# A change to a kernel

A Trainium2 kernel in raw Bass. Each change is traced through the code before it is run; then its result is given, and at the end why.

## The inputs

From the reference program:

~~~python
D_MODEL = 1024
BATCH = 1
SEQ = 512
DEPTH = 2
GRID_W = 64
CTX_LEN = 256
N_MIXERS = 2
N_FNET_LAYERS = (DEPTH + 1) // 2
N_RWKV_LAYERS = DEPTH // 2
N_VRES_LAYERS = N_RWKV_LAYERS - 1
FNET_GROUPS = 4
FNET_GROUP_DIM = D_MODEL // FNET_GROUPS
HEAD_SIZE = 64
N_HEADS = D_MODEL // HEAD_SIZE
D_DECAY_LORA = 64
D_AAA_LORA = 64
D_MV_LORA = 32
D_GATE_LORA = 128
N_DIRS = 2
N_EXPERTS = 16
D_EXPERT = 1024
CAPACITY_FACTOR = 2
NORM_EPS = 1e-6
LNX_EPS = 64e-5
HEAD_DIM = 64
N_GROUP_HEADS = 4
GROUP_WIDTH = N_GROUP_HEADS * HEAD_DIM
MIX_WIDTH = 4 * GROUP_WIDTH
MLA_Q_RANK = 256
MLA_KV_RANK = 128
MLA_NOPE = 64
MLA_ROPE = 32
MLA_V = 64
SWA_KV_HEADS = 2
SWA_WINDOW = 128
IDX_HEADS = 8
IDX_DIM = 32
DSA_TOPK = 256
FOX_HEADS = 4
D_FF = 4 * D_MODEL
ROPE_THETA = 10000.0
Q_BLOCK = 128
EPS = 1e-6
IN_WIDTH = sum(IN_SPLITS)
_drawn_inputs = setup_inputs
def setup_inputs(seed=0):
    out = dict(first_inputs(seed))
    for name, value in second_inputs(seed + 1).items():
        if name != "x":
            out[name + "_2"] = value
    return out
def setup_inputs(seed=0):
    import zlib
    import numpy as np
    out = dict(_drawn_inputs(seed))
    spreads = {}
    factors = {'ada_b': 3.033,
     'fnet_bo': 7.535,
     'rw_w1': 3.38,
     'rw_w2': 3.361,
     'rw_lnx_b': 8.0,
     'mla_q_norm_2': 8.0,
     'mla_kv_norm_2': 5.794,
     'swa_sinks_2': 8.0,
     'fox_b_f_2': 3.88}
    for name, (base, spread) in spreads.items():
        noise = np.random.default_rng([zlib.crc32(name.encode()), seed]).standard_normal(out[name].shape)
        drawn = base * np.exp(spread * noise) if base else spread * noise
        out[name] = __import__('jax').numpy.asarray(drawn.astype(out[name].dtype))
    for name, factor in factors.items():
        out[name] = (out[name] * factor).astype(out[name].dtype)
    return out
~~~

## The kernel

This version passes the check below. Parts that the changes do not touch are left out, as marked.

~~~python
import concourse.bass as bass
from concourse import mybir
from contextlib import ExitStack, contextmanager
import math
import numpy as np
D = 1024
KT = D // 128
NX, NC = 512, 256
NE = 16
CAPX, CAPC = 2 * NX // NE, 2 * NC // NE
FILL = CAPX + CAPC
HALF = 512
RING = 3
ADA_SLABS, FNET_SLABS, EXPERT_SLABS, RWKV_SLABS, LAYER_SLABS = 24, 4, 6, 10, 24
SLABS = ADA_SLABS + FNET_SLABS + 2 * NE * EXPERT_SLABS + RWKV_SLABS + 2 * LAYER_SLABS
WORK = 24 * 1024 + 256 + NX
LORA_SLAB = ADA_SLABS + FNET_SLABS + NE * EXPERT_SLABS + 7
CH, GC = 64, 4
# ... lines 19 to 41 left out
for _name, _w in [("cos64", 512), ("sin64", 512), ("cos32", 512), ("sin32", 512), ("rot64", 128), ("rot32", 128),
                  ("causal", 896), ("window", 896), ("upto", 896)]:
    TAB2[_name] = (_n, _n + _w)
# ... lines 45 to 52 stand in the diff
}
class Tally:
# ... lines 55 to 57 left out
    def at(self, more=0):
        v = self.n + more
# ... lines 60 to 65 stand in the diff
    def __init__(self, eng, K):
        self.eng, self.K = eng, K
        self.t = {k: Tally() for k in ("slab", "filled", "fed", "asked", "answered", "afilled", "masked", "weighted", "normalised")}
        self.bank, self.abank, self.width = 0, 0, 8
    def add(self, name):
        self.t[name].n += 1
        return 1
    def next(self, name):
        self.t[name].n += 1
        return self.t[name].at()
    def first_bank(self):
        self.bank = 0
        return self.t["filled"].at()
    def reuses(self):
        return self.bank >= self.width
    def reused(self):
        return self.t["filled"].at(1 - self.width)
    def next_bank(self):
        self.bank += 1
        return self.K.banks[(self.bank - 1) % self.width]
    def split_banks(self):
        self.bank, self.abank, self.width = 0, 0, 4
# ... lines 88 to 97 left out
        i, per = self.pair
# ... lines 99 to 104 left out
        for i, per in turn.loops:
# ... lines 106 to 111 left out
    def loop(self, name, turns):
        first = {k: t.n for k, t in self.t.items()}
        with self.eng.Fori(0, turns) as i:
            for k, t in self.t.items():
                t.loops.append((i, PER[name].get(k, 0)))
            yield i
            for k, t in self.t.items():
                t.loops.pop()
                got = t.n - first[k]
                if got and got != PER[name].get(k, 0):
                    self.K.wrong.add((name, k, got))
                if got:
                    t.n = first[k] + PER[name].get(k, 0) * turns
def build(nc, slabs_d, vecs_d, tabs1_d, tabs2_d, aux_d, x_d, ctx_d, out_d, spill_d):
# ... lines 126 to 130 left out
    with stack:
        def sb(name, shape):
            return stack.enter_context(nc.sbuf_tensor(name, shape, f32))
        def sem(name):
            return stack.enter_context(nc.semaphore(name))
        ring = [sb(f"ring{s}", [128, KT, HALF]) for s in range(RING)]
        resx, resc = sb("resx", [128, KT, NX]), sb("resc", [128, KT, NC])
        hx, hc = sb("hx", [128, KT, NX]), sb("hc", [128, KT, NC])
        vecs, tabs1 = sb("vecs_sb", [128, NVEC]), sb("tabs1_sb", [128, NTAB1])
        mod = sb("mod", [128, 2, 6, KT, 2])
        cell = sb("cell", [1, 1])[:, :]
        work = sb("work", [128, WORK])
# ... lines 143 to 148 stand in the diff
            wrong = set()
            banks = P
        K.ring = ring
        def vec(name):
            return vecs[:, VEC[name][0]:VEC[name][1]]
        def tab(name):
            return tabs1[:, TAB1[name][0]:TAB1[name][1]]
        def cut(whole, at, *shape):
            n = math.prod(shape)
            v = whole[:, at:at + n]
            if len(shape) == 2:
                v = v.rearrange("p (a b) -> p a b", a=shape[0])
            if len(shape) == 3:
                v = v.rearrange("p (a b c) -> p a b c", a=shape[0], b=shape[1])
            return v
        def flat(t):
            return t[:, :, :].rearrange("p a b -> p (a b)")
        ident, ones, headones = tab("ident"), tab("ones"), tab("headones")
# ... lines 167 to 181 left out
        htok = cut(work, 0, 6, D)
        o = 6 * D
        aff_wide, o = cut(work, o, 6, NE + 2), o + 6 * (NE + 2)
# ... lines 185 to 209 stand in the diff
        Vx, o = cut(work, o, KT, NX), o + KT * NX
        Kc, o = cut(work, o, KT, NC), o + KT * NC
# ... lines 212 to 218 left out
        NT, MT, QB, QK, BK, AM = ([] for _ in range(6))
# ... lines 220 to 242 left out
        T = MT
# ... lines 244 to 255 left out
        eye2 = tab("eye2")
# ... lines 257 to 322 left out
        PAIR_ACT += [(n_, d_, b_) for d_, b_, _ in UNITS for n_ in ("BK", "At")]
        PAIR_ACT += [("MV", d_, b_) for d_, b_, _ in UNITS]
        PAIR_ACT += [("T", d_, l_, b_) for l_ in range(1, 6) for d_, b_, _ in UNITS]
# ... lines 326 to 331 stand in the diff
        def _(sp):
            sp.dma_start(vecs[:, :], vecs_d).then_inc(tables_loaded, 16)
# ... lines 334 to 349 stand in the diff
            t = me.t
            def mm(out, lhsT, rhs, k, n):
                return pe.matmul(out, lhsT, rhs, start=(k == 0), stop=(k == n - 1))
            def square_sums(parts):
                pe.wait_ge(fed, me.next("fed"))
                pe.wait_ge(drained, me.first_bank())
                for sq, n, w in parts:
                    if me.reuses():
                        pe.wait_ge(drained, me.reused())
# ... lines 359 to 362 left out
            def transposed(parts):
                if me.reuses():
                    pe.wait_ge(drained, me.reused())
# ... lines 366 to 424 left out
            for f in range(KT):
                g, half = f // 2, f % 2
                for seg, tiles in ((0, range(0, 4)), (1, range(4, 6))):
                    if me.reuses():
                        pe.wait_ge(drained, me.reused())
                    b = me.next_bank()
                    n = 0
                    for part in range(2):
                        for j, tt in enumerate(tiles):
                            at = g * 512 + part * 256 + half * 128
# ... lines 435 to 441 left out
            pe.drain().then_inc(slab_used, 2)
            pe.wait_ge(fed, me.next("fed"))
            pe.wait_ge(drained, me.first_bank())
            for _ in range(2):
# ... lines 446 to 452 stand in the diff
                pe.wait_ge(drained, me.first_bank())
                def htile(k, tt):
                    return hx[:, k, tt * 128:(tt + 1) * 128] if tt < 4 else hc[:, k, (tt - 4) * 128:(tt - 3) * 128]
                if me.reuses():
                    pe.wait_ge(drained, me.reused())
# ... lines 458 to 470 left out
                if me.reuses():
                    pe.wait_ge(drained, me.reused())
                b = me.next_bank()
                for tt in range(tiles):
                    m = pe.transpose(b[:, tt * NE:(tt + 1) * NE], slot[0:NE, tt * 128:(tt + 1) * 128], ident[0:NE, 0:NE])
# ... lines 476 to 560 stand in the diff
            lora = me.next_slab()
            for j, what, mt, ns in W_MIX:
                segs = [(256, NX)] if what in "rg" else [(256, NX), (0, NC)]
                for half in range(ns):
                    if what in "wag":
                        w, first = lora, 128 * "wag".index(what)
                    else:
                        pe.wait_ge(slab_loaded[me.slot()], me.landed())
                        w, first = me.next_slab(), 0
                    pe.wait_ge(drained, me.first_bank())
# ... lines 571 to 581 left out
                    if what not in "wav":
                        pe.drain().then_inc(slab_used, 1)
            pe.wait_ge(slab_loaded[me.slot()], me.landed())
# ... lines 585 to 587 left out
            two = (slice(0, 64), slice(64, 128))
            def heads2(out, lhsT, rhs, k=0, n=1):
                for r in two:
# ... lines 591 to 599 stand in the diff
                for _ in range(n):
                    mm(K.banks[me.bank % me.width][:, :], headones, HG, 0, 1)
            def head_sums(x):
                pe.wait_ge(drained, me.reused())
                mm(me.next_bank()[:, :], headones, x, 0, 1).then_inc(filled, me.add("filled"))
            with me.loop("pair", KT) as i:
                me.pair = (i, {"dve": PER["pair"]["filled"], "act": PER["pair"]["afilled"]})
                pe.wait_ge(fed, me.next("fed"))
                pe.wait_ge(drained, me.first_bank())
                me.split_banks()
                for a, n in ((0, NC), (NC, NX)):
                    mm(me.next_bank()[:, 0:n], headones, ksq[:, a:a + n], 0, 1).then_inc(filled, me.add("filled"))
                for d in range(2):
                    rows = two[d]
# ... lines 614 to 776 left out
            with me.loop("layer", 2):
# ... lines 778 to 838 left out
                    mm(b[:, :], tab2(f"rot{d}"), tile(tl, j), 0, 1).then_inc(filled, me.add("filled"))
# ... lines 840 to 862 left out
                            mm(b[:, 0:k1 - k0], tile(qt, qj)[rows, q], tile(kt_, kj)[rows, k0:k1], 0, 1).then_inc(filled, me.add("filled"))
# ... lines 864 to 897 left out
                for half in range(2):
                    banks = [me.next_bank() for _ in range(4)]
                    for kg in range(4):
# ... lines 901 to 907 left out
                        pe.drain().then_inc(slab_used, 1)
            square_sums([(sq2, KT, NX)])
        @block.scalar
        def _(act):
            me = Side(act, K)
            t = me.t
            def root(x):
                act.wait_ge(asked, me.next("asked"))
                act.activation(x, x, ACT.Sqrt)
                act.drain().then_inc(answered, me.add("answered"))
            act.wait_ge(tables_loaded, 64)
            act.wait_ge(fed, 1)
            act.activation(cs[:, :, 0:2], vec("c").rearrange("p (k j) -> p k j", j=2), ACT.Silu)
            act.drain().then_inc(answered, me.add("answered"))
# ... lines 922 to 940 stand in the diff
            act.dma_start(spill_d, rxf).then_inc(spilled, 16)
            for what, dst in (("w", HW), ("g", HG)):
                act.wait_ge(asked, me.next("asked"))
# ... lines 944 to 948 left out
                act.drain().then_inc(answered, me.add("answered"))
# ... lines 950 to 1034 left out
        def _(v):
            me = Side(v, K)
            t = me.t
            def pass_on():
                v.memset(cell, 0.0)
            def tt(out, a, b, op):
                v.tensor_tensor(out, a, b, op)
            def ts(out, a, s1, op0, s2=None, op1=None):
                if op1 is None:
                    v.tensor_scalar(out, a, s1, None, op0)
                else:
                    v.tensor_scalar(out, a, s1, s2, op0, op1)
            def stt(out, a, s, b, op0, op1):
                v.scalar_tensor_tensor(out, a, s, b, op0, op1)
            def bc(x, *shape):
                return x.to_broadcast(list(shape))
# ... lines 1051 to 1130 left out
            for f in range(KT):
                for res, h, n, j in (segx, segc):
                    v.wait_ge(filled, me.next("filled"))
                    b = me.next_bank()
                    ts(tmp[:, 0:n], b[:, 0:n], vec("fnet_bo")[:, f:f + 1], ALU.add, mod[:, 0, 2, f, j:j + 1], ALU.mult)
                    v.drain().then_inc(drained, 1)
                    tt(res[:, f, :], res[:, f, :], tmp[:, 0:n], ALU.add)
# ... lines 1138 to 1144 stand in the diff
                v.drain().then_inc(fed, me.add("fed"))
                me.first_bank()
# ... lines 1147 to 1154 left out
                v.drain().then_inc(asked, me.add("asked"))
                v.wait_ge(answered, me.next("answered"))
# ... lines 1157 to 1179 left out
                for a, n, cap, first in ((0, NX, CAPX, 0.0), (NX, NC, CAPC, float(CAPX)))[:1 + ctx]:
                    part = left[0:NE, a:a + n]
# ... lines 1182 to 1198 left out
                v.tensor_copy(stok[:, 0:tiles, 0:NE], b[:, 0:tiles * NE].rearrange("p (t e) -> p t e", e=NE))
                v.drain().then_inc(drained, 1)
                v.memset(aff_wide[:, :, NE:NE + 2], 0.0)
# ... lines 1202 to 1293 stand in the diff
            hxg = hx[:, :, :].rearrange("p k (r c) -> p k r c", c=64)
# ... lines 1295 to 1771 left out
def shape_tables():
# ... lines 1773 to 1795 left out
        half = d // 2
# ... lines 1797 to 1822 left out
    first = np.zeros((128, 4096))
# ... lines 1824 to 1826 left out
def lay_out(i):
# ... lines 1828 to 1830 left out
    slabs = np.zeros((SLABS, 128, 4096), f)
    n = 0
    def add(w):
        nonlocal n
        k, cols = w.shape
        for c in range(0, cols, 512):
            part = w[:, c:c + 512]
# ... lines 1838 to 1851 stand in the diff
    n += 2
# ... lines 1853 to 1865 left out
    cols = [np.arange(e - s, e) for s, e in zip(sizes, ends)]
    (acq, ackv, akr, bq, bk, bv, cq, ck, cv, cqi, cki, cw, dq, dk, dv, df) = cols
    swap = np.concatenate([np.arange(64 * h, 64 * h + 64) for h in (0, 2, 1, 3)])
    order = np.concatenate([acq, ackv, bq[swap], bk, cq, ck, cqi, dq, dk, np.tile(akr, 4), np.tile(cki, 4), bv, cv, dv, cw, df])
# ... lines 1870 to 1916 left out
~~~

## The check

Each version is built for the chip and then run in the instruction-level simulator with its race detector on. The run must end, and the outputs must be finite and agree with the reference within bounds. A version can fail by a data race, a semaphore race, a deadlock, NaN or inf, wrong values, a read of memory that it has not written, or a refusal by the build. The simulator fills memory that was never written with NaN and refuses most reads of bytes that still belong to an earlier tile.

## Change 1, to the kernel above

~~~diff
--- before.py
+++ after.py
@@ -45,8 +45,8 @@
     _n += _w
 NTAB2 = _n
 PER = {
-    "expert_ctx": dict(slab=12, filled=32, fed=7, asked=4, answered=4),
-    "expert": dict(slab=12, filled=24, fed=7, asked=4, answered=4),
+    "expert_ctx": dict(slab=12, fed=1),
+    "expert": dict(slab=12, fed=1),
     "pair": dict(slab=0, filled=95, fed=27, asked=4, answered=4, afilled=62, masked=36),
     "layer": dict(slab=24, filled=271, fed=10, asked=22, answered=21, afilled=64, weighted=16, normalised=16),
     "ada": dict(slab=3, filled=3, fed=0, asked=0, answered=0),
@@ -60,6 +60,37 @@
         for i, per in self.loops:
             v = i * per + v
         return v
+EX_PE = {
+    True: ["xs0", "xs1", "xsc", "putx", "putc", "g0", "u0", "g1", "T0", "u1", "T1", "d0", "d1",
+           "sx0", "sx1", "sx2", "sx3", "sc0", "sx4", "sx5", "sx6", "sx7", "sc1"],
+    False: ["xs0", "xs1", "putx", "g0", "u0", "g1", "T0", "u1", "T1", "d0", "d1"] + [f"sx{_f}" for _f in range(8)],
+}
+EX_DVE = {
+    True: ["xs0", "xs1", "xsc", "putx", "putc", "hid0", "hid1", "ys0", "ys1",
+           "sx0", "sx1", "sx2", "sx3", "sc0", "sx4", "sx5", "sx6", "sx7", "sc1"],
+    False: ["xs0", "xs1", "putx", "hid0", "hid1", "ys0", "ys1"] + [f"sx{_f}" for _f in range(8)],
+}
+EX_ACT = ["g0", "g1", "T0", "T1"]
+EX_BANK = {
+    True: {
+        "xs0": (0, "dve", "sx3", 1), "xs1": (1, "dve", "sc0", 1), "xsc": (2, "dve", "sc0", 1),
+        "putx": (3, "dve", "sc1", 1), "putc": (4, "dve", "sx5", 1),
+        "g0x": (5, "dve", "sx6", 1), "g0c": (6, "dve", "sx7", 1), "u0x": (7, "dve", "sc1", 1), "u0c": (0, "dve", "xs0", 0),
+        "g1x": (1, "dve", "xs1", 0), "g1c": (2, "dve", "xsc", 0), "T0x": (3, "dve", "putx", 0), "T0c": (4, "dve", "putc", 0),
+        "u1x": (5, "act", "g0", 0), "u1c": (6, "act", "g0", 0), "d0x": (7, "dve", "hid0", 0), "d0c": (0, "dve", "hid0", 0),
+        "T1x": (1, "act", "g1", 0), "T1c": (2, "act", "g1", 0), "d1x": (3, "act", "T0", 0), "d1c": (4, "act", "T0", 0),
+        "sx0": (5, "dve", "hid1", 0), "sx1": (6, "dve", "hid1", 0), "sx2": (7, "dve", "ys0", 0), "sx3": (0, "dve", "ys0", 0),
+        "sc0a": (1, "act", "T1", 0), "sc0b": (2, "act", "T1", 0), "sx4": (3, "dve", "ys1", 0), "sx5": (4, "dve", "ys1", 0),
+        "sx6": (5, "dve", "sx0", 0), "sx7": (6, "dve", "sx1", 0), "sc1a": (7, "dve", "sx2", 0), "sc1b": (3, "dve", "sx4", 0),
+    },
+    False: {
+        "xs0": (0, "dve", "ys0", 1), "xs1": (1, "act", "T1", 1), "putx": (2, "dve", "ys1", 1),
+        "g0x": (3, "dve", "sx5", 1), "u0x": (4, "dve", "sx6", 1), "g1x": (5, "dve", "sx7", 1), "T0x": (6, "dve", "sx3", 1),
+        "u1x": (7, "dve", "sx4", 1), "d0x": (0, "dve", "xs0", 0), "T1x": (1, "dve", "xs1", 0), "d1x": (2, "dve", "putx", 0),
+        "sx0": (3, "act", "g0", 0), "sx1": (4, "dve", "hid0", 0), "sx2": (5, "act", "g1", 0), "sx3": (6, "act", "T0", 0),
+        "sx4": (7, "dve", "hid1", 0), "sx5": (3, "dve", "sx0", 0), "sx6": (4, "dve", "sx1", 0), "sx7": (5, "dve", "sx2", 0),
+    },
+}
 def place_in(order, name):
     return order.index(name) + 1
 class Side:
@@ -143,6 +174,7 @@
         P = [stack.enter_context(nc.psum_tensor(f"bank{i}", [128, 512], f32)) for i in range(8)]
         slab_loaded = [sem(f"slab_loaded{s}") for s in range(RING)]
         filled_act, drained_act, masked, spilled, pe_steps, weighted, normalised = (sem(n) for n in ("filled_act", "drained_act", "masked", "spilled", "pe_steps", "weighted", "normalised"))
+        ex_filled, ex_drained, ex_drained_act = (sem(n) for n in ("ex_filled", "ex_drained", "ex_drained_act"))
         slab_used, filled, drained, fed, mix_used = (sem(n) for n in ("slab_used", "filled", "drained", "fed", "mix_used"))
         asked, answered, tables_loaded, aux_loaded, stored = (sem(n) for n in ("asked", "answered", "tables_loaded", "aux_loaded", "stored"))
         class K:
@@ -185,25 +217,26 @@
         stok, o = cut(work, o, 6, NE + 2), o + 6 * (NE + 2)
         aff = aff_wide[:, :, 0:NE]
         amax, o = cut(work, o, 6), o + 6
-        affe, o = cut(work, o, 2, 6), o + 12
         affT, o = cut(work, o, 768), o + 768
         left, o = cut(work, o, 768), o + 768
         slot, o = cut(work, o, 768), o + 768
         top8, o = cut(work, o, 8), o + 8
         pickx, o = cut(work, o, 4, 2 * CAPX), o + 8 * CAPX
         pickc, o = cut(work, o, 2, 2 * CAPC), o + 4 * CAPC
-        xtok, o = cut(work, o, D), o + D
-        ctok, o = cut(work, o, D // 2), o + D // 2
-        eselx, o = cut(work, o, 2 * CAPX), o + 2 * CAPX
-        eselc, o = cut(work, o, 2 * CAPC), o + 2 * CAPC
-        xsT, o = [cut(work, o + j * KT * 96, KT, 96) for j in range(2)], o + 2 * KT * 96
-        hid, o = [cut(work, o + j * KT * 96, KT, 96) for j in range(2)], o + 2 * KT * 96
-        gact, o = cut(work, o, 4, 96), o + 4 * 96
+        wpickx, o = cut(work, o, 4, 2 * CAPX), o + 8 * CAPX
+        wpickc, o = cut(work, o, 2, 2 * CAPC), o + 4 * CAPC
+        xsTx, o = cut(work, o, KT, 2 * CAPX), o + KT * 2 * CAPX
+        xsTc, o = cut(work, o, KT, 2 * CAPC), o + KT * 2 * CAPC
+        gactx, o = cut(work, o, 2, HALF), o + 2 * HALF
+        gactc, o = cut(work, o, 2, HALF // 2), o + HALF
+        hidx, o = cut(work, o, HALF), o + HALF
+        hidc, o = cut(work, o, HALF // 2), o + HALF // 2
+        hidTx, o = cut(work, o, KT, 2 * CAPX), o + KT * 2 * CAPX
+        hidTc, o = cut(work, o, KT, 2 * CAPC), o + KT * 2 * CAPC
         putx, o = cut(work, o, NX), o + NX
         putc, o = cut(work, o, NC), o + NC
-        gate, o = cut(work, o, 2), o + 2
         ysx, o = cut(work, o, D), o + D
-        ysc, o = cut(work, o, D), o + D
+        ysc, o = cut(work, o, 2, HALF // 2), o + HALF
         ones768, o = cut(work, o, 768), o + 768
         Rx, o = cut(work, 0, KT + 1, NX), (KT + 1) * NX
         Kx, o = cut(work, o, KT, NX), o + KT * NX
@@ -326,6 +359,18 @@
         PAIR_ACT += [("WU", d_, b_) for d_, b_, _ in UNITS]
         def mask_no(d, l, b):
             return 6 * l + 3 * d + b + 1
+        def ex_count(order, l, i, name, first=0):
+            per = {c: len(order[c]) if isinstance(order, dict) else len(order) for c in (True, False)}
+            names = order[l == 0] if isinstance(order, dict) else order
+            return i * per[l == 0] + (first + (NE // 2 * per[True] if l else 0) + place_in(names, name))
+        def ex_pe(l, i, name):
+            return ex_count(EX_PE, l, i, name)
+        def ex_dve(l, i, name):
+            return ex_count(EX_DVE, l, i, name, len(EX_DVE[True]))
+        def ex_act(l, i, name):
+            return ex_count(EX_ACT, l, i, name)
+        def ex_bank(l, name):
+            return P[EX_BANK[l == 0][name][0]]
         W_MIX = [(1, "w", 1, 1), (4, "a", 1, 1), (5, "g", 1, 1), (0, "r", 4, 2), (2, "k", 4, 2), (3, "v", 4, 2)]
         block = stack.enter_context(nc.Block())
         @block.sync
@@ -334,16 +379,39 @@
             sp.dma_start(tabs1[:, :], tabs1_d).then_inc(tables_loaded, 16)
             sp.dma_start(resx[:, :, :], x_d.rearrange("(k p) t -> p k t", p=128)).then_inc(tables_loaded, 16)
             sp.dma_start(resc[:, :, :], ctx_d.rearrange("(k p) t -> p k t", p=128)).then_inc(tables_loaded, 16)
-            for s in range(RING):
-                sp.dma_start(flat(ring[s]), slabs_d[s]).then_inc(slab_loaded[s], 16)
-            rounds = SLABS // RING
-            with sp.Fori(1, rounds) as i:
-                for s in range(RING):
-                    sp.wait_ge(slab_used, i * RING + (s - RING + 1))
-                    sp.dma_start(flat(ring[s]), slabs_d[i * RING + s]).then_inc(slab_loaded[s], 16)
-            for n in range(rounds * RING, SLABS):
-                sp.wait_ge(slab_used, n - RING + 1)
-                sp.dma_start(flat(ring[n % RING]), slabs_d[n]).then_inc(slab_loaded[n % RING], 16)
+            def load(n, first=None):
+                sp.dma_start(flat(ring[n % RING]), slabs_d[n] if first is None else slabs_d[first]).then_inc(slab_loaded[n % RING], 16)
+            def single(first, last, apart):
+                for n in range(first, last):
+                    sp.wait_ge(slab_used, n + 1 - apart)
+                    load(n + RING)
+            def experts(l, first, apart):
+                others = {1: ("act", "g0"), 3: ("dve", "hid0"), 5: ("act", "g1"), 7: ("dve", "hid1"), 10: ("dve", "ys0"), 11: ("dve", "ys1")}
+                with sp.Fori(0, NE // 2) as i:
+                    by_pe = 0
+                    for q in range(12):
+                        if q in others:
+                            engine, step = others[q]
+                            if engine == "act":
+                                sp.wait_ge(ex_drained_act, ex_act(l, i, step))
+                            else:
+                                sp.wait_ge(ex_drained, ex_dve(l, i, step))
+                        else:
+                            by_pe += 1
+                            sp.wait_ge(slab_used, i * 6 + (first - apart + by_pe))
+                        n = first + q + RING
+                        load(n, i * 12 + n)
+            for n in range(RING):
+                load(n)
+            e0 = ADA_SLABS + FNET_SLABS
+            r0 = e0 + NE * EXPERT_SLABS
+            e1 = r0 + RWKV_SLABS
+            l0 = e1 + NE * EXPERT_SLABS
+            single(0, e0, 0)
+            experts(0, e0, 0)
+            single(r0, e1, 48)
+            experts(1, e1, 48)
+            single(l0, SLABS - RING, 96)
         @block.tensor
         def _(pe):
             me = Side(pe, K)
@@ -446,7 +514,6 @@
                 dense(None, [(hx, NX), (hc, NC)])
             def moe(l, ctx):
                 tiles = 6 if ctx else 4
-                S_ = CAPX + CAPC if ctx else CAPX
                 W = NX + NC * ctx
                 square_sums([(sqx, KT, NX)] + [(sqc, KT, NC)] * ctx)
                 pe.wait_ge(fed, me.next("fed"))
@@ -476,85 +543,111 @@
                 m.then_inc(filled, me.add("filled"))
                 pe.wait_ge(fed, me.next("fed"))
                 pe.wait_ge(drained, me.first_bank())
-                def bank():
-                    pe.wait_ge(drained, me.reused())
-                    return me.next_bank()
                 def slab():
                     pe.wait_ge(slab_loaded[me.slot()], me.landed())
                     return me.next_slab()
-                with me.loop("expert_ctx" if ctx else "expert", NE // 2):
-                    for half in range(2):
-                        b = bank()
-                        for tt in range(4):
-                            m = mm(b[:, :], pickx[:, tt, :], htok[:, tt, half * 512:(half + 1) * 512], tt, 4)
-                        m.then_inc(filled, me.add("filled"))
-                    if ctx:
-                        b = bank()
+                with me.loop("expert_ctx" if ctx else "expert", NE // 2) as i:
+                    def bank(name):
+                        b, engine, step, before = EX_BANK[ctx][name]
+                        if engine == "dve":
+                            pe.wait_ge(ex_drained, ex_dve(l, i - before, step))
+                        else:
+                            pe.wait_ge(ex_drained_act, ex_act(l, i - before, step))
+                        return P[b]
+                    def rows_x(b, stationary, w, k):
+                        for j in range(2):
+                            m = mm(b[64 * j:64 * j + 64, :], stationary[:, k, 64 * j:64 * j + 64], w[:, 4 * j + k % 4, :], k, KT)
+                        return m
+                    def rows_c(b, stationary, w, k):
                         for half in range(2):
-                            for tt in range(2):
-                                m = mm(b[half * 64:half * 64 + 64, :], pickc[:, tt, :], htok[:, 4 + tt, half * 512:(half + 1) * 512], tt, 2)
-                        m.then_inc(filled, me.add("filled"))
-                    b = bank()
-                    for j in range(2):
-                        for tt in range(4):
-                            out = b[0:CAPX, j:j + 1] if ctx else b[j * CAPX:(j + 1) * CAPX, 0:1]
-                            m = mm(out, pickx[:, tt, j * CAPX:(j + 1) * CAPX], affe[:, j, tt:tt + 1], tt, 4)
+                            for j in range(2):
+                                s = 64 * half + 32 * j
+                                m = mm(b[s:s + 32, 0:256], stationary[:, k, 32 * j:32 * j + 32], w[:, 4 * j + k % 4, 256 * half:256 * half + 256], k, KT)
+                        return m
+                    def first_half(bx, bcx, sx, sc):
+                        w = slab()
+                        for k in range(4):
+                            m = rows_x(bx, sx, w, k)
                         if ctx:
-                            for tt in range(2):
-                                m = mm(b[CAPX:S_, j:j + 1], pickc[:, tt, j * CAPC:(j + 1) * CAPC], affe[:, j, 4 + tt:5 + tt], tt, 2)
-                    if ctx:
-                        m = mm(b[0:2 * CAPC, NC:2 * NC], eselc[0:NE, :], slot[0:NE, NX:W], 0, 1)
-                    m.then_inc(filled, me.add("filled"))
-                    mm(bank()[:, 0:NX], eselx[0:NE, :], slot[0:NE, 0:NX], 0, 1).then_inc(filled, me.add("filled"))
-                    pe.wait_ge(fed, me.next("fed"))
-                    for half in range(2):
-                        b = bank()
+                            for k in range(4):
+                                m = rows_c(bcx, sc, w, k)
+                        m.then_inc(slab_used, 1)
+                    def second_half(bx, bcx, sx, sc):
+                        w = slab()
+                        if ctx:
+                            for k in range(4, 8):
+                                rows_c(bcx, sc, w, k)
+                        for k in range(4, 8):
+                            m = rows_x(bx, sx, w, k)
+                        m.then_inc(ex_filled, 1)
+                    def turned(h):
+                        bx = bank(f"T{h}x")
                         for q in range(4):
-                            m = pe.transpose(b[:, q * 128:(q + 1) * 128], xtok[:, half * 512 + q * 128:half * 512 + (q + 1) * 128], ident)
-                        m.then_inc(filled, me.add("filled"))
-                    if ctx:
-                        b = bank()
-                        pe.sem_inc(pe_steps)
-                        for f in range(KT):
-                            if f == 4:
-                                pe.drain()
-                            rows = slice(f // 4 * 64, f // 4 * 64 + 64)
-                            m = pe.transpose(b[:, f * 64:(f + 1) * 64], ctok[rows, f % 4 * 128:(f % 4 + 1) * 128], ident[rows, rows])
-                        m.then_inc(filled, me.add("filled"))
-                    pe.wait_ge(fed, me.next("fed"))
-                    for j in range(2):
-                        for _ in range(4):
-                            w = slab()
-                            b = bank()
-                            for m4 in range(4):
-                                for k in range(KT):
-                                    m = mm(b[:, m4 * FILL:(m4 + 1) * FILL], w[:, k, m4 * 128:(m4 + 1) * 128], xsT[j][:, k, :], k, KT)
-                            m.then_inc(filled, me.add("filled"))
-                            pe.drain().then_inc(slab_used, 1)
+                            m = mm(bx[:, q * 128:(q + 1) * 128], hidx[:, q * 128:(q + 1) * 128], ident, 0, 1)
+                        if ctx:
+                            bcx = bank(f"T{h}c")
+                            for q in range(2):
+                                m = mm(bcx[:, q * 128:(q + 1) * 128], hidc[:, q * 128:(q + 1) * 128], ident, 0, 1)
+                        m.then_inc(ex_filled, 1)
+                    pe.wait_ge(fed, me.t["fed"].at())
                     me.add("fed")
                     for half in range(2):
-                        for j in range(2):
-                            if half == 0:
-                                pe.wait_ge(fed, me.next("fed"))
-                            w = slab()
-                            if ctx or j == 0:
-                                b = bank()
-                            rows = slice(0, S_) if ctx else slice(j * CAPX, (j + 1) * CAPX)
-                            for k in range(KT):
-                                m = mm(b[rows, :], hid[j][:, k, 0:S_], w[:, k, :], k, KT)
-                            if ctx or j:
-                                m.then_inc(filled, me.add("filled"))
-                            pe.drain().then_inc(slab_used, 1)
+                        b = bank(f"xs{half}")
+                        for q in range(4):
+                            f = 4 * half + q
+                            for tt in range(4):
+                                m = mm(b[:, q * 128:(q + 1) * 128], htok[:, tt, f * 128:(f + 1) * 128], pickx[:, tt, :], tt, 4)
+                        m.then_inc(ex_filled, 1)
+                    if ctx:
+                        b = bank("xsc")
+                        for f in range(KT):
+                            for tt in range(2):
+                                m = mm(b[:, f * 64:(f + 1) * 64], htok[:, 4 + tt, f * 128:(f + 1) * 128], pickc[:, tt, :], tt, 2)
+                        m.then_inc(ex_filled, 1)
+                    b = bank("putx")
+                    for tt in range(4):
+                        m = mm(b[:, tt * 128:(tt + 1) * 128], wpickx[:, tt, :], ident, 0, 1)
+                    m.then_inc(ex_filled, 1)
+                    if ctx:
+                        b = bank("putc")
+                        for tt in range(2):
+                            for half in range(2):
+                                m = mm(b[64 * half:64 * half + 64, tt * 128:(tt + 1) * 128], wpickc[:, tt, :], ident, 0, 1)
+                        m.then_inc(ex_filled, 1)
+                    pe.wait_ge(ex_drained, ex_dve(l, i, "xsc" if ctx else "xs1"))
+                    for h in range(2):
+                        for what in "gu":
+                            if (what, h) == ("u", 1):
+                                pe.wait_ge(ex_drained, ex_dve(l, i, "hid0"))
+                                turned(0)
+                            bx = bank(f"{what}{h}x")
+                            bcx = bank(f"{what}{h}c") if ctx else None
+                            first_half(bx, bcx, xsTx, xsTc)
+                            second_half(bx, bcx, xsTx, xsTc)
+                    d0x, d0c = bank("d0x"), bank("d0c") if ctx else None
+                    pe.wait_ge(ex_drained_act, ex_act(l, i, "T0"))
+                    first_half(d0x, d0c, hidTx, hidTc)
+                    pe.wait_ge(ex_drained, ex_dve(l, i, "hid1"))
+                    turned(1)
+                    d1x, d1c = bank("d1x"), bank("d1c") if ctx else None
+                    first_half(d1x, d1c, hidTx, hidTc)
+                    pe.wait_ge(ex_drained_act, ex_act(l, i, "T1"))
+                    second_half(d0x, d0c, hidTx, hidTc)
+                    second_half(d1x, d1c, hidTx, hidTc)
+                    pe.wait_ge(ex_drained, ex_dve(l, i, "putc" if ctx else "putx"))
                     for half in range(2):
-                        pe.wait_ge(fed, me.next("fed"))
+                        pe.wait_ge(ex_drained, ex_dve(l, i, f"ys{half}"))
                         for f in range(4 * half, 4 * half + 4):
-                            mm(bank()[:, :], ysx[:, f * 128:(f + 1) * 128], putx, 0, 1).then_inc(filled, me.add("filled"))
-                            if ctx and f % 2:
-                                b = bank()
-                                for q in range(2):
-                                    m = mm(b[:, q * NC:(q + 1) * NC], ysc[0:2 * CAPC, (f - 1 + q) * 128:(f + q) * 128], putc[0:2 * CAPC, :], 0, 1)
-                                m.then_inc(filled, me.add("filled"))
-                pe.wait_ge(drained, me.first_bank())
+                            mm(bank(f"sx{f}")[:, :], ysx[:, f * 128:(f + 1) * 128], putx, 0, 1).then_inc(ex_filled, 1)
+                        if ctx:
+                            ba, bb = bank(f"sc{half}a"), bank(f"sc{half}b")
+                            for c in range(2):
+                                for q, b in ((0, ba), (1, bb)):
+                                    rows = slice(64 * q, 64 * q + 64)
+                                    m = mm(b[:, c * NC:(c + 1) * NC], ysc[rows, half, c * 128:(c + 1) * 128], putc[rows, :], 0, 1)
+                            m.then_inc(ex_filled, 1)
+                pe.wait_ge(ex_drained, ex_dve(l, NE // 2 - 1, "sc1" if ctx else "sx7"))
+                me.first_bank()
             moe(0, True)
             square_sums([(sqx, KT, NX), (sqc, KT, NC)])
             pe.wait_ge(slab_loaded[me.slot()], me.landed())
@@ -591,9 +684,7 @@
                     m = pe.matmul(out[r], lhsT[r], rhs[r], start=(k == 0), stop=(k == n - 1))
                 return m
             def turn2(out, in_):
-                lower, upper = two
-                pe.transpose(out[lower], in_[lower], eye2[lower])
-                return pe.matmul(out[upper], in_[upper], eye2[upper], start=True, stop=True)
+                return heads2(out, in_, eye2)
             def keep_warm(n):
                 if me.reuses():
                     pe.wait_ge(drained, me.reused())
@@ -922,19 +1013,28 @@
             root(rstd)
             def moe(l, ctx):
                 tiles = 6 if ctx else 4
-                S_ = CAPX + CAPC if ctx else CAPX
                 root(rstd[:, 0:NX + NC * ctx])
                 act.wait_ge(asked, me.next("asked"))
                 act.activation(aff[:, 0:tiles, :], aff[:, 0:tiles, :], ACT.Exp)
                 act.drain().then_inc(answered, me.add("answered"))
-                me.first_bank()
-                with me.loop("expert_ctx" if ctx else "expert", NE // 2):
-                    me.bank += 8 if ctx else 6
-                    for _ in range(4):
-                        b, _ = me.next_bank(), me.next_bank()
-                        act.wait_ge(asked, me.next("asked"))
-                        act.activation(gact[:, :, 0:S_], b[:, 0:4 * FILL].rearrange("p (a b) -> p a b", a=4)[:, :, 0:S_], ACT.Silu)
-                        act.drain().then_inc(answered, me.add("answered"))
+                with me.loop("expert_ctx" if ctx else "expert", NE // 2) as i:
+                    def silu(h):
+                        bx = ex_bank(l, f"g{h}x")
+                        act.wait_ge(ex_filled, ex_pe(l, i, f"g{h}"))
+                        if ctx:
+                            act.activation(gactc[:, h, :], ex_bank(l, f"g{h}c")[:, 0:256], ACT.Silu)
+                        act.activation(gactx[:, h, :], bx[:, :], ACT.Silu).then_inc(ex_drained_act, 1)
+                    def turned(h):
+                        act.wait_ge(ex_filled, ex_pe(l, i, f"T{h}"))
+                        if ctx:
+                            act.activation(hidTc[:, 4 * h:4 * h + 4, :].rearrange("p (a c) n -> p c a n", a=2),
+                                           ex_bank(l, f"T{h}c")[:, 0:256].rearrange("p (c a n) -> p c a n", c=2, a=2), ACT.Copy)
+                        act.activation(hidTx[:, 4 * h:4 * h + 4, :], ex_bank(l, f"T{h}x")[:, :].rearrange("p (q n) -> p q n", q=4),
+                                       ACT.Copy).then_inc(ex_drained_act, 1)
+                    silu(0)
+                    silu(1)
+                    turned(0)
+                    turned(1)
             moe(0, True)
             root(rstd)
             act.wait_ge(asked, me.next("asked"))
@@ -1138,7 +1238,6 @@
                     v.drain()
             def moe(l, ctx):
                 tiles = 6 if ctx else 4
-                S_ = CAPX + CAPC if ctx else CAPX
                 W = NX + NC * ctx
                 segs = [segx, segc] if ctx else [segx]
                 norm(segs, [sqx, sqc], rstd, modulated(l, 1))
@@ -1202,92 +1301,63 @@
                 v.memset(stok[:, :, NE:NE + 2], -1.0)
                 v.drain()
                 def picks(first):
-                    for j in range(2):
-                        tt(pickx[:, :, j * CAPX:(j + 1) * CAPX], bc(tab("iota_row")[:, 0:CAPX].unsqueeze(1), 128, 4, CAPX),
-                           bc(stok[:, 0:4, bass.ds(first + j, 1)], 128, 4, CAPX), ALU.is_equal)
-                        if ctx:
-                            tt(pickc[:, :, j * CAPC:(j + 1) * CAPC], bc(tab("iota_row")[:, CAPX:CAPX + CAPC].unsqueeze(1), 128, 2, CAPC),
-                               bc(stok[:, 4:6, bass.ds(first + j, 1)], 128, 2, CAPC), ALU.is_equal)
-                            v.tensor_copy(eselc[0:NE, j * CAPC:(j + 1) * CAPC], bc(ident[0:NE, bass.ds(first + j, 1)], NE, CAPC))
-                        v.tensor_copy(eselx[0:NE, j * CAPX:(j + 1) * CAPX], bc(ident[0:NE, bass.ds(first + j, 1)], NE, CAPX))
-                        v.tensor_copy(affe[:, j, 0:tiles].unsqueeze(2), aff_wide[:, 0:tiles, bass.ds(first + j, 1)])
+                    e2 = bass.ds(first, 2)
+                    v.tensor_tensor(pickx.rearrange("p t (j s) -> p t j s", j=2), bc(tab("iota_row")[:, 0:CAPX].unsqueeze(1).unsqueeze(1), 128, 4, 2, CAPX),
+                                    bc(stok[:, 0:4, e2].unsqueeze(3), 128, 4, 2, CAPX), ALU.is_equal)
+                    if ctx:
+                        v.tensor_tensor(pickc.rearrange("p t (j s) -> p t j s", j=2), bc(tab("iota_row")[:, CAPX:CAPX + CAPC].unsqueeze(1).unsqueeze(1), 128, 2, 2, CAPC),
+                                        bc(stok[:, 4:6, e2].unsqueeze(3), 128, 2, 2, CAPC), ALU.is_equal)
+                    v.drain()
+                    if ctx:
+                        v.tensor_tensor(wpickc.rearrange("p t (j s) -> p t j s", j=2), pickc.rearrange("p t (j s) -> p t j s", j=2),
+                                        bc(aff_wide[:, 4:6, e2].unsqueeze(3), 128, 2, 2, CAPC), ALU.mult)
+                    return v.tensor_tensor(wpickx.rearrange("p t (j s) -> p t j s", j=2), pickx.rearrange("p t (j s) -> p t j s", j=2),
+                                           bc(aff_wide[:, 0:4, e2].unsqueeze(3), 128, 4, 2, CAPX), ALU.mult)
+                if ctx:
+                    picks(0).then_inc(ex_drained, len(EX_DVE[True]))
                     v.drain().then_inc(fed, me.add("fed"))
-                if not ctx:
-                    for j in range(2):
-                        v.memset(xsT[j][:, :, CAPX:FILL], 0.0)
-                picks(0)
-                me.first_bank()
+                else:
+                    picks(0).then_inc(fed, me.add("fed"))
                 with me.loop("expert_ctx" if ctx else "expert", NE // 2) as e:
                     for half in range(2):
-                        v.wait_ge(filled, me.next("filled"))
-                        v.tensor_copy(xtok[:, half * 512:(half + 1) * 512], me.next_bank()[:, :])
-                        v.drain().then_inc(drained, 1)
+                        v.wait_ge(ex_filled, ex_pe(l, e, f"xs{half}"))
+                        v.tensor_copy(xsTx[:, 4 * half:4 * half + 4, :], ex_bank(l, f"xs{half}")[:, :].rearrange("p (q n) -> p q n", q=4)).then_inc(ex_drained, 1)
                     if ctx:
-                        v.wait_ge(filled, me.next("filled"))
-                        v.tensor_copy(ctok, me.next_bank()[:, :])
-                        v.drain().then_inc(drained, 1)
-                    v.drain().then_inc(fed, me.add("fed"))
-                    v.wait_ge(filled, me.next("filled"))
-                    b = me.next_bank()
+                        v.wait_ge(ex_filled, ex_pe(l, e, "xsc"))
+                        v.tensor_copy(xsTc, ex_bank(l, "xsc")[:, :].rearrange("p (f n) -> p f n", f=KT)).then_inc(ex_drained, 1)
+                    v.wait_ge(ex_filled, ex_pe(l, e, "putx"))
+                    v.tensor_copy(putx, ex_bank(l, "putx")[:, :]).then_inc(ex_drained, 1)
                     if ctx:
-                        v.tensor_copy(gate[0:S_, :], b[0:S_, 0:2])
-                        ts(putc[0:2 * CAPC, :], b[0:2 * CAPC, NC:2 * NC], tab("iota_col")[0:2 * CAPC, 1:2], ALU.is_equal)
-                    else:
-                        v.tensor_copy(gate[:, 0:1], b[:, 0:1])
-                    v.drain().then_inc(drained, 1)
-                    v.wait_ge(filled, me.next("filled"))
-                    ts(putx, me.next_bank()[:, 0:NX], tab("iota_col")[:, 0:1], ALU.is_equal)
-                    v.drain().then_inc(drained, 1)
+                        v.wait_ge(ex_filled, ex_pe(l, e, "putc"))
+                        v.tensor_copy(putc, ex_bank(l, "putc")[:, 0:NC]).then_inc(ex_drained, 1)
+                    picks(e * 2 + 2).then_inc(fed, me.add("fed"))
+                    for h in range(2):
+                        v.wait_ge(ex_filled, ex_pe(l, e, f"u{h}"))
+                        v.wait_ge(ex_drained_act, ex_act(l, e, f"g{h}"))
+                        bx = ex_bank(l, f"u{h}x")
+                        if ctx:
+                            v.tensor_tensor(hidc, gactc[:, h, :], ex_bank(l, f"u{h}c")[:, 0:256], ALU.mult)
+                        v.tensor_tensor(hidx, gactx[:, h, :], bx[:, :], ALU.mult).then_inc(ex_drained, 1)
                     for half in range(2):
-                        v.wait_ge(filled, me.next("filled"))
-                        b = me.next_bank()[:, :].rearrange("p (f s) -> p f s", f=4)
-                        for j in range(2):
-                            v.tensor_copy(xsT[j][:, 4 * half:4 * half + 4, 0:CAPX], b[:, :, j * CAPX:(j + 1) * CAPX])
-                        v.drain().then_inc(drained, 1)
-                    if ctx:
-                        v.wait_ge(filled, me.next("filled"))
-                        b = me.next_bank()[:, :].rearrange("p (f s) -> p f s", f=KT)
-                        for j in range(2):
-                            v.tensor_copy(xsT[j][:, :, CAPX:S_], b[:, :, j * CAPC:(j + 1) * CAPC])
-                        v.drain().then_inc(drained, 1)
-                    v.drain().then_inc(fed, me.add("fed"))
-                    picks(e * 2 + 2)
-                    for j in range(2):
-                        for half in range(2):
-                            v.wait_ge(filled, me.next("filled"))
-                            me.next_bank()
-                            v.wait_ge(filled, me.next("filled"))
-                            bu = me.next_bank()
-                            pass_on()
-                            v.drain().then_inc(asked, me.add("asked"))
-                            v.wait_ge(answered, me.next("answered"))
-                            tt(hid[j][:, 4 * half:4 * half + 4, 0:S_], gact[:, :, 0:S_], bu[:, 0:4 * FILL].rearrange("p (a b) -> p a b", a=4)[:, :, 0:S_], ALU.mult)
-                            v.drain().then_inc(drained, 2)
-                        v.drain().then_inc(fed, me.add("fed"))
+                        v.wait_ge(ex_filled, ex_pe(l, e, f"d{half}"))
+                        bx, at = ex_bank(l, f"d{half}x"), 512 * half
+                        if ctx:
+                            v.tensor_copy(ysc[:, half, :], ex_bank(l, f"d{half}c")[:, 0:256])
+                        v.tensor_copy(ysx[:, at:at + 512], bx[:, :]).then_inc(ex_drained, 1)
                     for half in range(2):
-                        cols = slice(half * 512, (half + 1) * 512)
-                        if not ctx:
-                            v.wait_ge(filled, me.next("filled"))
-                            ts(ysx[:, cols], me.next_bank()[:, :], gate[:, 0:1], ALU.mult)
-                            v.drain().then_inc(drained, 1)
-                        for j in range(2 * ctx):
-                            v.wait_ge(filled, me.next("filled"))
-                            b = me.next_bank()
-                            ts(ysx[j * CAPX:(j + 1) * CAPX, cols], b[0:CAPX, :], gate[0:CAPX, j:j + 1], ALU.mult)
-                            ts(ysc[j * CAPC:(j + 1) * CAPC, cols], b[CAPX:S_, :], gate[CAPX:S_, j:j + 1], ALU.mult)
-                            v.drain().then_inc(drained, 1)
-                        v.drain().then_inc(fed, me.add("fed"))
-                    for f in range(KT):
-                        v.wait_ge(filled, me.next("filled"))
-                        b = me.next_bank()
-                        stt(resx[:, f, :], b[:, :], mod[:, l, 5, f, 0:1], resx[:, f, :], ALU.mult, ALU.add)
-                        v.drain().then_inc(drained, 1)
-                        if ctx and f % 2:
-                            v.wait_ge(filled, me.next("filled"))
-                            b = me.next_bank()
+                        for f in range(4 * half, 4 * half + 4):
+                            v.wait_ge(ex_filled, ex_pe(l, e, f"sx{f}"))
+                            v.scalar_tensor_tensor(resx[:, f, :], ex_bank(l, f"sx{f}")[:, :], mod[:, l, 5, f, 0:1], resx[:, f, :], ALU.mult, ALU.add).then_inc(ex_drained, 1)
+                        if ctx:
+                            v.wait_ge(ex_filled, ex_pe(l, e, f"sc{half}"))
                             for q in range(2):
-                                stt(resc[:, f - 1 + q, :], b[:, q * NC:(q + 1) * NC], mod[:, l, 5, f - 1 + q, 1:2], resc[:, f - 1 + q, :], ALU.mult, ALU.add)
-                            v.drain().then_inc(drained, 1)
+                                b = ex_bank(l, f"sc{half}{'ab'[q]}")
+                                for c in range(2):
+                                    f = 4 * half + 2 * q + c
+                                    m = v.scalar_tensor_tensor(resc[:, f, :], b[:, c * NC:(c + 1) * NC], mod[:, l, 5, f, 1:2], resc[:, f, :], ALU.mult, ALU.add)
+                            m.then_inc(ex_drained, 1)
+                me.first_bank()
+                v.drain()
             moe(0, True)
             norm([segx, segc], [sqx, sqc], rstd, modulated(1, 0))
             v.drain()
@@ -1838,14 +1908,22 @@
             slabs[n].reshape(128, 8, 512)[:, 0:k // 128, 0:part.shape[1]] = part.reshape(k // 128, 128, -1).transpose(1, 0, 2)
             n += 1
     def moe(l):
+        nonlocal n
         for e in range(0, NE, 2):
-            for j in range(2):
-                for h in range(2):
-                    add(g["moe_wg"][l, e + j][:, 512 * h:512 * h + 512])
-                    add(g["moe_wu"][l, e + j][:, 512 * h:512 * h + 512])
+            def halves(w, h):
+                nonlocal n
+                for kk in range(2):
+                    for j in range(2):
+                        part = g[w][l, e + j][512 * kk:512 * kk + 512, 512 * h:512 * h + 512]
+                        slabs[n].reshape(128, 8, 512)[:, 4 * j:4 * j + 4, :] = part.reshape(4, 128, 512).transpose(1, 0, 2)
+                    n += 1
             for h in range(2):
-                for j in range(2):
-                    add(g["moe_wd"][l, e + j][:, 512 * h:512 * h + 512])
+                halves("moe_wg", h)
+                halves("moe_wu", h)
+            first = n
+            halves("moe_wd", 0)
+            halves("moe_wd", 1)
+            slabs[[first + 1, first + 2]] = slabs[[first + 2, first + 1]]
     for l in range(2):
         add(g["ada_w"][l])
     slabs[n], slabs[n + 1] = fnet1, fnet2
~~~

### Trace

**Step 1. Hunks, in diff order.**
- `PER`: the expert entries become `slab=12, fed=1`.
- `EX_PE`, `EX_DVE`, `EX_ACT`, `EX_BANK`: step orders and the bank table.
- Three semaphores: `ex_filled`, `ex_drained`, `ex_drained_act`.
- `work` cuts: affe, xtok, ctok, esel, gate go; wpick, hidx, hidT and others come.
- `ex_count` and its helpers compute wait values.
- Sync: loads split into `single` and `experts`.
- PE: the expert body is rewritten, and `turn2` becomes two matmuls.
- Scalar: Silu and transposed copies are ordered by the new semaphores.
- Vector: picks, copies, products and residual adds.
- `lay_out`: expert slabs are packed in K halves, with a swap among the wd slabs.

**Step 2. Space.** htok is 6144. aff_wide and stok bring 6360, amax 6366, affT/left/slot 8670, top8 8678, picks 9318 and weighted picks 9958. xsT reaches 11494, gact 13030, hid 13798, hidT 15334, put 16102, ysx 17126, ysc 17638 and ones768 18406. WORK is 25344. The old end was 18100; whether a left-out cut lives in those extra 306 floats during the experts is not printed.

**Step 3. Counters.** With ctx, PE makes 5+8+10 = 23 increments per trip and DVE 5+4+10 = 19; without, 19 and 15. ACT makes 4. The code order matches the lists: T0 is issued just before u1, and T1 before d0 and d1 finish. `m.then_inc(ex_drained, 1)` after sc stands outside the q loop, so it counts once.

`ex_dve(0, i - 1, "sc1")` at i=0 is -19+19+19 = 19, met by `picks(0).then_inc(ex_drained, len(EX_DVE[True]))`. At i=7 it is 133. Layer 0 ends at 19+152 = 171. In layer 1, sx7 at i=0 gives -15+171+15 = 171, already met. `ex_act(1, -1, "T1")` is -4+32+4 = 32, the end of layer 0. Each semaphore has one incrementing engine, so no foreign increment can satisfy a wait.

**Step 4. fed.** DVE adds one before the loop and one per trip through `picks(e * 2 + 2)`. PE enters with value n and waits n+i, then adds. Trip 0 needs the initial picks, trip 7 those made in trip 6. Both sides leave at n+8, and PER says 1, so `K.wrong` stays empty for it. `slab` is 12: two halves for each of g0, u0, g1, u1, d0, d1.

**Step 5. Slab ring.** In a trip PE releases q=0,2,4,6,8,9 by `slab_used`, and ACT/DVE steps stand for 1,3,5,7,10,11. Trip 0 of layer 0 waits 29 to 34 on slab_used; trip 7 ends at 76. r0=124, so `single(r0, e1, 48)` starts at 77. e1=134 gives 87 first; l0=230 gives 135. All join up. Since 12 is divisible by RING, `ring[n % RING]` names the right slot on every trip.

Can SP block PE? PE needs slab 10 for d0's second half; it is loaded after hid1, which needs only u1 and g1. Slab 11 follows the d0 first-half release. Slab 13 waits for ys0, already reachable. No cycle.

**Step 6. Banks with ctx.** Bank 0: xs0, u0c (waits xs0), d0c (hid0), sx3 (ys0), next xs0 (sx3). Bank 1: xs1, g1x, T1x, sc0a, gated by xs1, g1, T1, sc0. Bank 2 is alike with xsc. Bank 3: putx, T0x (putx), d1x (T0), sx4 (ys1), sc1b (sx4), next putx (sc1). Bank 4: putc, T0c, d1c, sx5. Bank 5: g0x, u1x (g0), sx0 (hid1), sx6 (sx0). Bank 6: g0c, u1c, sx1, sx7. Bank 7: u0x, d0x (hid0), sx2 (ys0), sc1a (sx2), next u0x (sc1). Each names the reader of the previous user.

Without ctx, bank 3 goes g0x, sx0, sx5; bank 6 T0x, sx3; bank 7 u1x, sx4; bank 0 xs0, d0x. The waits g0, sx0, T0, hid1 and ys0 fit. The first trip of a layer is covered by `pe.wait_ge(drained, me.first_bank())` before it, and the exit by the last sc1 or sx7.

**Step 7. Open accumulations.** d0 and d1 are open together, in banks 7/0 and 3/4. `rows_x` alternates 64-row outputs, `rows_c` four 32-row outputs at 0, 32, 64, 96. The Trainium skill's PSUM page says a start clears bits per bank and 32-partition quadrant, so these groups do not clear one another. The sc products use row tiles 0 and 64 at once; could they collide? `ba, bb` are separate banks, which removes the row-tile hazard.

**Step 8. Buffer reuse.** hidx is rewritten for h=1 after `ex_pe(l, e, "u1")`, and T0 precedes u1 on PE, where matmuls complete in order. hidT's upper half is written while PE reads k 0..3 only. Picks are rewritten after putc (or putx without ctx), the last PE reader. gact of trip i+1 follows a PE g0 issued after PE had waited hid1. resx is revisited after waits and the drain in `picks`.

**Step 9. Increments without drain.** ACT writes gactc and then increments on gactx; DVE does likewise for hidc/hidx, ysc/ysx and the sc adds. The Trainium skill says engine-attached updates fire on completion and that these queues are strict FIFO. It does not spell out how a race detector credits the earlier instruction. Inside `picks`, `v.drain()` separates writing pickx from reading it. This remains the main uncertainty.

**Step 10. Arithmetic.** xs gives [feature, slot], so the transpose is not needed. Slab rows 4j+k%4 hold K tile k of expert j. hidc partition 64·half+32j+s maps to hidden 512h+256·half+128q, and ACT's `(a c)` rearrange stores tile 4h+2·half+q. ysc yields f=4·half+2q+c, the index used by the add. The wd order after the swap is d0k0, d1k0, d0k1, d1k1, as consumed. Gates move into wpick; column 16 is -1 in stok and 0 in aff_wide, so the extra picks on trip 7 stay inside 18 columns.

**Step 11. Operands.** Each DVE product has at most one PSUM input. The broadcasts have three free dimensions, as the three-pattern layout takes. `turn2` on identity halves gives the same transpose. All 128 partitions of the c banks are written before being read.

**Step 12. Weighing.** No printed line yields a failure. The riskiest new access is hidx rewritten for h=1, closed by `v.wait_ge(ex_filled, ex_pe(l, e, f"u{h}"))`. If a failure came, a race over the undrained increments would be likeliest. The forecast is a pass.

Verdict before the run: it passes the check (chance of passing: 70 in 100).

### Result

The version passed the check. It also gave the right result on a Trainium2 chip.

## Why change 1 passed

A near version failed with a semaphore race:

~~~text
SemaphoreRace: PE (I-1006) increments semaphore 113:slab_used from 30 to 31 and is not ordered after SP (I-12818)'s wait for it >= 30, which can be met by Activation (I-7020) (incremented it to 30) and also by this update: on hardware the wait may pass after either.
~~~

From that version to this one:

~~~diff
--- before.py
+++ after.py
@@ -380,14 +380,37 @@
             sp.dma_start(resx[:, :, :], x_d.rearrange("(k p) t -> p k t", p=128)).then_inc(tables_loaded, 16)
             sp.dma_start(resc[:, :, :], ctx_d.rearrange("(k p) t -> p k t", p=128)).then_inc(tables_loaded, 16)
-            for s in range(RING):
-                sp.dma_start(flat(ring[s]), slabs_d[s]).then_inc(slab_loaded[s], 16)
-            rounds = SLABS // RING
-            with sp.Fori(1, rounds) as i:
-                for s in range(RING):
-                    sp.wait_ge(slab_used, i * RING + (s - RING + 1))
-                    sp.dma_start(flat(ring[s]), slabs_d[i * RING + s]).then_inc(slab_loaded[s], 16)
-            for n in range(rounds * RING, SLABS):
-                sp.wait_ge(slab_used, n - RING + 1)
-                sp.dma_start(flat(ring[n % RING]), slabs_d[n]).then_inc(slab_loaded[n % RING], 16)
+            def load(n, first=None):
+                sp.dma_start(flat(ring[n % RING]), slabs_d[n] if first is None else slabs_d[first]).then_inc(slab_loaded[n % RING], 16)
+            def single(first, last, apart):
+                for n in range(first, last):
+                    sp.wait_ge(slab_used, n + 1 - apart)
+                    load(n + RING)
+            def experts(l, first, apart):
+                others = {1: ("act", "g0"), 3: ("dve", "hid0"), 5: ("act", "g1"), 7: ("dve", "hid1"), 10: ("dve", "ys0"), 11: ("dve", "ys1")}
+                with sp.Fori(0, NE // 2) as i:
+                    by_pe = 0
+                    for q in range(12):
+                        if q in others:
+                            engine, step = others[q]
+                            if engine == "act":
+                                sp.wait_ge(ex_drained_act, ex_act(l, i, step))
+                            else:
+                                sp.wait_ge(ex_drained, ex_dve(l, i, step))
+                        else:
+                            by_pe += 1
+                            sp.wait_ge(slab_used, i * 6 + (first - apart + by_pe))
+                        n = first + q + RING
+                        load(n, i * 12 + n)
+            for n in range(RING):
+                load(n)
+            e0 = ADA_SLABS + FNET_SLABS
+            r0 = e0 + NE * EXPERT_SLABS
+            e1 = r0 + RWKV_SLABS
+            l0 = e1 + NE * EXPERT_SLABS
+            single(0, e0, 0)
+            experts(0, e0, 0)
+            single(r0, e1, 48)
+            experts(1, e1, 48)
+            single(l0, SLABS - RING, 96)
         @block.tensor
         def _(pe):
@@ -1000,9 +1023,6 @@
                         act.wait_ge(ex_filled, ex_pe(l, i, f"g{h}"))
                         if ctx:
-                            act.activation(gactc[:, h, :], ex_bank(l, f"g{h}c")[:, 0:256], ACT.Silu).then_inc(slab_used, 1)
-                            act.activation(gactx[:, h, :], bx[:, :], ACT.Silu).then_inc(ex_drained_act, 1)
-                        else:
-                            act.activation(gactx[:, h, 0:256], bx[:, 0:256], ACT.Silu).then_inc(slab_used, 1)
-                            act.activation(gactx[:, h, 256:512], bx[:, 256:512], ACT.Silu).then_inc(ex_drained_act, 1)
+                            act.activation(gactc[:, h, :], ex_bank(l, f"g{h}c")[:, 0:256], ACT.Silu)
+                        act.activation(gactx[:, h, :], bx[:, :], ACT.Silu).then_inc(ex_drained_act, 1)
                     def turned(h):
                         act.wait_ge(ex_filled, ex_pe(l, i, f"T{h}"))
@@ -1317,18 +1337,12 @@
                         bx = ex_bank(l, f"u{h}x")
                         if ctx:
-                            v.tensor_tensor(hidc, gactc[:, h, :], ex_bank(l, f"u{h}c")[:, 0:256], ALU.mult).then_inc(slab_used, 1)
-                            v.tensor_tensor(hidx, gactx[:, h, :], bx[:, :], ALU.mult).then_inc(ex_drained, 1)
-                        else:
-                            v.tensor_tensor(hidx[:, 0:256], gactx[:, h, 0:256], bx[:, 0:256], ALU.mult).then_inc(slab_used, 1)
-                            v.tensor_tensor(hidx[:, 256:512], gactx[:, h, 256:512], bx[:, 256:512], ALU.mult).then_inc(ex_drained, 1)
+                            v.tensor_tensor(hidc, gactc[:, h, :], ex_bank(l, f"u{h}c")[:, 0:256], ALU.mult)
+                        v.tensor_tensor(hidx, gactx[:, h, :], bx[:, :], ALU.mult).then_inc(ex_drained, 1)
                     for half in range(2):
                         v.wait_ge(ex_filled, ex_pe(l, e, f"d{half}"))
                         bx, at = ex_bank(l, f"d{half}x"), 512 * half
                         if ctx:
-                            v.tensor_copy(ysc[:, half, :], ex_bank(l, f"d{half}c")[:, 0:256]).then_inc(slab_used, 1)
-                            v.tensor_copy(ysx[:, at:at + 512], bx[:, :]).then_inc(ex_drained, 1)
-                        else:
-                            v.tensor_copy(ysx[:, at:at + 256], bx[:, 0:256]).then_inc(slab_used, 1)
-                            v.tensor_copy(ysx[:, at + 256:at + 512], bx[:, 256:512]).then_inc(ex_drained, 1)
+                            v.tensor_copy(ysc[:, half, :], ex_bank(l, f"d{half}c")[:, 0:256])
+                        v.tensor_copy(ysx[:, at:at + 512], bx[:, :]).then_inc(ex_drained, 1)
                     for half in range(2):
                         for f in range(4 * half, 4 * half + 4):
~~~

It holds most narrowly at the slab releases, where steps of three engines now tell SP that a slab is free, though in the expert loop only PE reads slabs. A trip has twelve slabs. PE releases six through `m.then_inc(slab_used, 1)`. The other six are covered by separate waits: `sp.wait_ge(ex_drained_act, ex_act(l, i, step))` and `sp.wait_ge(ex_drained, ex_dve(l, i, step))`. In the printed code each of these three semaphores has one incrementing engine, so a value names one event.

The near version let ACT and DVE also increment `slab_used`. With 28 releases before the experts, PE's g0 first half makes 29, the Silu with `.then_inc(slab_used, 1)` makes 30, and PE's next release, likely u0's first half, makes 31. Nothing on PE waits for that Silu there. PE could therefore have made 30 itself, and SP's wait for 30 could be met by either, as the message says.

The rule behind the message: an increment that a wait did not count, and by which the wait could also be met in place of one that it counted, must be ordered after the wait or after the increments that the wait counted. By count, reaching 30 through u0's first half would still find g0's second half read, since the Trainium skill says matmuls complete in program order. Harm on the chip from this wait looks unlikely; no chip run of the near version is shown.

The trace in hindsight. The forecast was right. Steps 3 and 5 decided it: one incrementing engine per new semaphore, and PE's releases at q=0,2,4,6,8,9 apart from the ACT and DVE steps. Step 3 applied that rule to the new semaphores only; the danger of mixing engines on `slab_used` was never named.

Step 3 is false at "at i=7 it is 133": `ex_dve(0, i - 1, "sc1")` there is 6·19+19+19 = 152, and 133 belongs to i=6. The end value 171 is correct.

Step 9's doubt about ACT and DVE increments placed on the last of several instructions is settled: the simulator accepted them, and the chip's result was right. Step 2's doubt about 306 extra floats rested on left-out cuts; the pass closes it.

To carry over. When releases of a shared ring move from one engine to several, check that each increment that a wait on the release count did not count is ordered after the wait or after the increments that the wait counted. Separate semaphores, each incremented by one engine on its compute instructions or drains, close this, provided the per-trip counts are recomputed.
